# A change to a kernel

A Trainium2 kernel in Tile. Each change is traced through the code before it is run; then its result is given, and at the end why.

## The inputs

From the reference program:

~~~python
D_MODEL = 1024
BATCH = 1
SEQ = 1024
DEPTH = 2
MIX_WIDTH = 2 * D_MODEL
HEAD_DIM = 64
BLOCK = 128
SWA_HEADS = (MIX_WIDTH // 4) // HEAD_DIM
SWA_KV_HEADS = SWA_HEADS // 4
SWA_WINDOW = 128
FOX_HEADS = (MIX_WIDTH // 4) // HEAD_DIM
SSM_HEAD_DIM = 64
SSM_HEADS = (MIX_WIDTH // 2) // SSM_HEAD_DIM
SSM_GROUPS = 2
SSM_STATE = 128
SSM_CONV = 4
SSM_CHUNK = 128
MEM_TOKENS = 256
MEM_HEADS = 4
MEM_HEAD_DIM = D_MODEL // MEM_HEADS
ROPE_THETA = 10000.0
EPS = 1e-6
NEG_INF = -1e30
SWA_W = SWA_HEADS * HEAD_DIM
SWA_KV_W = SWA_KV_HEADS * HEAD_DIM
FOX_W = FOX_HEADS * HEAD_DIM
SSM_W = SSM_HEADS * SSM_HEAD_DIM
SSM_BC_W = SSM_GROUPS * SSM_STATE
SSM_CONV_W = SSM_W + 2 * SSM_BC_W
IN_SPLITS = (SWA_W, SWA_KV_W, SWA_KV_W, SWA_W,
             FOX_W, FOX_W, FOX_W, FOX_HEADS, FOX_W,
             SSM_W, SSM_CONV_W, SSM_HEADS)
IN_W = SWA_W + 2 * SWA_KV_W + SWA_W + 4 * FOX_W + FOX_HEADS + SSM_W + SSM_CONV_W + SSM_HEADS
_drawn_inputs = setup_inputs
def setup_inputs(seed: int = 0) -> dict:
    key = jax.random.key(seed)
    ks = jax.random.split(key, 20)
    f32 = jnp.float32
    def nrm(k, shape, scale):
        return jax.random.normal(k, shape, f32) * scale
    dt0 = jnp.exp(jax.random.uniform(ks[7], (DEPTH, SSM_HEADS), f32, np.log(1e-3), np.log(1e-1)))
    return {
        "x": nrm(ks[0], (BATCH, SEQ, D_MODEL), 1.0),
        "mem": nrm(ks[1], (BATCH, MEM_TOKENS, D_MODEL), 1.0),
        "norm_mix_w": 1.0 + nrm(ks[2], (DEPTH, D_MODEL), 0.02),
        "w_in": nrm(ks[3], (DEPTH, D_MODEL, IN_W), D_MODEL ** -0.5),
        "b_forget": jax.random.uniform(ks[4], (DEPTH, FOX_HEADS), f32, 1.0, 6.0),
        "swa_sinks": nrm(ks[5], (DEPTH, SWA_HEADS), 0.5),
        "conv_w": nrm(ks[6], (DEPTH, SSM_CONV, SSM_CONV_W), SSM_CONV ** -0.5),
        "conv_b": nrm(ks[8], (DEPTH, SSM_CONV_W), 0.02),
        "dt_bias": dt0 + jnp.log(-jnp.expm1(-dt0)),
        "a_log": jnp.log(jax.random.uniform(ks[9], (DEPTH, SSM_HEADS), f32, 1.0, 16.0)),
        "d_skip": 1.0 + nrm(ks[10], (DEPTH, SSM_HEADS), 0.1),
        "ssm_norm_w": 1.0 + nrm(ks[11], (DEPTH, SSM_W), 0.02),
        "w_out": nrm(ks[12], (DEPTH, MIX_WIDTH, D_MODEL), MIX_WIDTH ** -0.5),
        "norm_xq_w": 1.0 + nrm(ks[13], (DEPTH, D_MODEL), 0.02),
        "norm_mem_w": 1.0 + nrm(ks[14], (DEPTH, D_MODEL), 0.02),
        "w_mq": nrm(ks[15], (DEPTH, D_MODEL, D_MODEL), D_MODEL ** -0.5),
        "w_mk": nrm(ks[16], (DEPTH, D_MODEL, D_MODEL), D_MODEL ** -0.5),
        "w_mv": nrm(ks[17], (DEPTH, D_MODEL, D_MODEL), D_MODEL ** -0.5),
        "w_mo": nrm(ks[18], (DEPTH, D_MODEL, D_MODEL), D_MODEL ** -0.5),
        "final_norm_w": 1.0 + nrm(ks[19], (D_MODEL,), 0.02),
    }
def setup_inputs(seed=0):
    import zlib
    import numpy as np
    out = dict(_drawn_inputs(seed))
    spreads = {}
    factors = {'swa_sinks': 8.0,
     'ssm_norm_w': 3.573,
     'norm_xq_w': 8.0,
     'norm_mem_w': 8.0,
     'final_norm_w': 2.837}
    for name, (base, spread) in spreads.items():
        noise = np.random.default_rng([zlib.crc32(name.encode()), seed]).standard_normal(out[name].shape)
        drawn = base * np.exp(spread * noise) if base else spread * noise
        out[name] = __import__('jax').numpy.asarray(drawn.astype(out[name].dtype))
    for name, factor in factors.items():
        out[name] = (out[name] * factor).astype(out[name].dtype)
    return out
~~~

## The kernel

This version passes the check below. Parts that the changes do not touch are left out, as marked.

~~~python
from contextlib import ExitStack
from itertools import chain
import numpy as np
import concourse.bass as bass
from concourse import mybir
F32 = mybir.dt.float32
F32R = mybir.dt.float32r
BF16 = mybir.dt.bfloat16
AF = mybir.ActivationFunctionType
ALU = mybir.AluOpType
AX = mybir.AxisListType
PSUM = bass.MemoryType.PSUM
P = 128
D = 1024
T = 1024
L = 2
KT = D // P
NB = T // P
HALF = 512
MT = 256
EPS = 1e-6
NEG = -1e30
TURN = 2.2
T_QB, T_KB, T_GB, T_QA, T_KA, T_GA, T_XBC = 0, 4, 8, 12, 16, 17, 21
N_FM = 33
LAST = (3, 0)
PIECES = (344, 320, 342, 342, 340)
O_V, O_Z = 24, 664
def f(ap):
    return ap.bitcast(F32)
class Net:
    def __init__(self, ctx, tc, a, out):
# ... lines 33 to 36 left out
        self.ready, self.ratio, self.clock = set(), 1.0, 0.0
        self.alt = 0
        self.nb, self.ntp = 3, 2
    def psum(self):
        return self.tc.tile_pool(name=self.nm("pq"), bufs=1, reuse_waits="tile", space=PSUM)
    def pool(self, name, bufs=2, side=None):
        kw = {} if side is None else {"side": side}
        return self.tc.tile_pool(name=name, bufs=bufs, reuse_waits="tile", **kw)
    def nm(self, s):
        self.n += 1
        return f"{s}_{self.n}"
    def tile(self, pool, shape, dt, tag, bufs=None):
        kw = {} if bufs is None else {"bufs": bufs}
        return pool.tile(shape, dt, tag=tag, name=self.nm(tag), **kw)
    def dma(self, dst, src):
        if dst.dtype == F32R:
            dst, src = f(dst), f(src)
        self.nc.sync.dma_start(dst, src)
    def hi(self, out, in_, scale=None):
        if scale is None:
            self.nc.scalar.copy(out, in_)
        else:
            self.nc.scalar.activation(out, in_, AF.Copy, bias=0.0, scale=scale)
    def lo(self, out, in_, hi, scale=None, eng=None):
        if scale is not None:
# ... lines 62 to 67 stand in the diff
            wp, tag, n = (self.wp, "w", 5) if pool is None else (pool, "x", 3)
            st = self.tile(wp, [P, 512], F32, tag + "st", 3)
            self.dma(st, src[:, s * 512 : (s + 1) * 512])
            if first is not None and s == 0:
                self.dma(first, self.a["memT"][:, 0:2, :])
            hi = self.tile(wp, [P, 512], F32R, tag + "hi", n)
            lo = self.tile(wp, [P, 512], F32R, tag + "lo", n)
            self.hi(hi, st)
            self.lo(lo, st, hi, eng=self.nc.vector if self.alt_w and s or first is not None else self.nc.gpsimd)
            parts.append((hi, lo))
        return parts
    def mm3(self, ps, ahi, alo, bhi, blo, first, last):
        mm = self.nc.tensor.matmul
        mm(ps, ahi, bhi, start=first, stop=False)
        mm(ps, alo, bhi, start=False, stop=False)
        mm(ps, ahi, blo, start=False, stop=last)
    def acc(self):
        return self.tile(self.pp, [P, HALF], F32, "acc", 2)
    def ps(self, tag, bufs=1, n=HALF):
        return self.tile(self.pq, [P, n], F32, tag, bufs)
# ... lines 88 to 97 left out
    def persistent(self):
        tc, ctx = self.tc, self.ctx
        self.pp = ctx.enter_context(tc.tile_pool(name="pp", bufs=2, space=PSUM))
        self.cp = ctx.enter_context(tc.tile_pool(name="cp", bufs=1))
        self.wp = ctx.enter_context(tc.tile_pool(name="wp", bufs=5))
        self.hp = ctx.enter_context(tc.tile_pool(name="hp", bufs=1))
        dr = ctx.enter_context(tc.tile_pool(name="dr", bufs=1, space=bass.MemoryType.DRAM))
        def dram(name, shape, dt=F32):
            return self.tile(dr, shape, dt, name)
# ... lines 107 to 109 left out
        self.vD = dram("v_st", [10, P, NB, P], F32R)
        self.zD = dram("z_st", [NB, P, D])
        self.gD = dram("g_st", [8, P, T])
        self.xsD = dram("xs_st", [NB, P, D + 256])
# ... lines 114 to 116 left out
        self.srD = dram("sr_st", [NB, 4, 32, 512], F32R)
        self.oner = dram("ones_st", [2, T], F32R)
        self.xD = dram("x_st", [KT, P, T])
        self.kDs = [[dram(f"mk{l}_{s}", [P, KT, MT], F32R) for s in ("hi", "lo")] for l in range(L)]
        self.mvDs = [[dram(f"mv{l}_{s}", [P, 2, D], F32R) for s in ("hi", "lo")] for l in range(L)]
    def constants(self):
        nc = self.nc
        self.ones = self.const("ones", [P, P])
        nc.vector.memset(self.ones, 1.0)
        self.onecol = self.const("onecol", [P, 1])
        nc.vector.memset(self.onecol, 1.0 / D)
        self.mhalf = self.const("mhalf", [P, 4])
        nc.scalar.activation(self.mhalf, self.ones[:, :4], AF.Copy, bias=0.0, scale=-0.5)
        self.ident = self.const("ident", [P, P])
    def const(self, name, shape, dt=F32):
        return self.tile(self.cp, shape, dt, name)
    def setup(self):
        nc, a, const = self.nc, self.a, self.const
        self.triu = const("triu", [P, P])
        self.dma(self.triu, a["triu"])
        self.slow = const("slow", [P, P])
        self.dma(self.slow, a["slow"])
# ... lines 139 to 146 stand in the diff
        self.cdec = const("cdec", [P, NB, 16])
        with self.pool("su", 1) as pool:
            nmask = self.tile(pool, [P, P], F32, "nmask")
            self.dma(nmask, a["nmask"])
            nc.vector.tensor_copy(self.nmaskb, nmask)
    def fixed_rows(self):
        nc, a = self.nc, self.a
        with self.pool("fr", 1) as pool:
# ... lines 155 to 164 left out
            for c in range(NB):
                self.dma(self.srD[c].rearrange("b r t -> (b r) t"), zero[:, :512])
            for b in range(4):
                self.dma(self.slD[b, 0:2, :], oner)
                self.dma(self.srD[:, b, 2:10, :].rearrange("c r t -> r c t"), indr[:, None, :].to_broadcast([8, NB, 512]))
# ... lines 170 to 178 left out
    def spread(self, pool, ps, nch, rr):
        nc = self.nc
        with self.tc.high_priority(100):
# ... lines 182 to 186 left out
            B3 = [P, nch, P]
            nc.vector.tensor_tensor(
                out=dg[:, :nch], in0=self.ident[:, None, :].to_broadcast(B3),
                in1=rs[:, :nch, None].to_broadcast(B3), op=ALU.mult,
            )
        self.rs = rs
        yield (self.clock + 5.0,)
        n = nch * P
        pb = self.tp()
        nc.tensor.matmul(pb[:, :n], self.ones, dg[:, :nch].rearrange("p c d -> p (c d)"), start=True, stop=True)
# ... lines 197 to 207 left out
    def normed(self, pool, x, wcol, rr, n, hi, lo):
# ... lines 209 to 213 left out
        self.lo(lo, t[:, :n], hi, eng=nc.gpsimd if self.alt else nc.vector)
    def norm_half(self, pool, xs, accs, w, half):
        yield (self.clock + 3.0,)
        rr = yield from self.rstd(pool, accs, HALF)
        c = slice(half * HALF, (half + 1) * HALF)
        for k in range(KT):
            self.normed(pool, xs[k], w[:, k : k + 1], rr, HALF, self.hhi[:, k, c], self.hlo[:, k, c])
    def load_w(self, pool, src, n, tag):
        t = self.tile(pool, [P, n], F32, tag, 1)
        self.dma(t, src)
        return t
# ... lines 225 to 259 left out
    def proj_half(self, ws, half):
        return (yield from self.proj(ws, slice(half * HALF, (half + 1) * HALF), HALF))
    def proj(self, ws, c, n):
        ps = self.acc()[:, :n]
        for k in range(KT):
            whi, wlo = ws[k // 4]
            s = slice((k % 4) * P, (k % 4 + 1) * P)
            self.mm3(ps, whi[:, s], wlo[:, s], self.hhi[:, k, c], self.hlo[:, k, c], k == 0, k == KT - 1)
            yield 0.64 * n / HALF
        return ps
    def tokmaj(self, l, pools, first, norm):
        nc = self.nc
        mm = nc.tensor.matmul
        W = max(PIECES)
        with self.pool("tm", 2, side="right") as pool:
            self.fdt = self.tile(pool, [P, NB, 24], F32, "fdt", 1)
            ws = {}
            def load(pc):
                n = PIECES[pc]
                hi = self.tile(pool, [P, KT, W], F32R, "tmh")
                lo = self.tile(pool, [P, KT, W], F32R, "tml")
                src = self.a[f"w_tm{pc}"][l]
                for k in range(0, KT, 2):
                    st = self.tile(pool, [P, 2, W], F32, "tms", 3)
                    self.dma(st[:, :, :n], src[:, k : k + 2, :])
                    o = hi[:, k : k + 2, :n]
                    self.hi(o, st[:, :, :n])
                    self.lo(lo[:, k : k + 2, :n], st[:, :, :n], o, eng=nc.gpsimd)
                ws[pc] = (hi, lo)
            def run(pc, c):
                n = PIECES[pc]
                hi, lo = ws[pc]
                ps = self.acc() if c % 2 else self.big()
                cs = slice(c * P, (c + 1) * P)
                for k in range(KT):
                    mm(ps[:, :n], self.hhi[:, k, cs], hi[:, k, :n], start=k == 0, stop=False)
                    mm(ps[:, :n], self.hhi[:, k, cs], lo[:, k, :n], start=False, stop=False)
                    mm(ps[:, :n], self.hlo[:, k, cs], hi[:, k, :n], start=False, stop=k == KT - 1)
                    yield n / 800
                if pc < 2:
# ... lines 300 to 303 left out
                    self.lo(vt[:, :, 1, :], src5, vt[:, :, 0, :])
# ... lines 305 to 310 left out
                else:
                    z0 = sum(PIECES[:pc]) - O_Z
                    zt = self.tile(pool, [P, W], F32, "zt")
                    nc.scalar.activation(zt[:, :n], ps[:, :n], AF.Tanh, scale=0.5)
                    nc.vector.scalar_tensor_tensor(zt[:, :n], zt[:, :n], 1.0, ps[:, :n], ALU.add, ALU.mult)
                    self.dma(self.zD[c, :, z0 : z0 + n], zt[:, :n])
# ... lines 317 to 320 left out
            def gate_z():
                for pc in range(2, len(PIECES)):
                    load(pc)
                    for c in range(NB):
# ... lines 325 to 328 left out
            self.ratio, self.nb, self.alt_w = 0.0, 1, False
# ... lines 330 to 332 left out
                self.fixed_rows()
            self.run(values(1))
            self.weave(self.gates(l), gate_z())
    def gates(self, l):
        nc, a = self.nc, self.a
        with self.pool("gt", 1) as pool:
            W = [P, NB, 24]
            bias = self.load_w(pool, a["fdt_bias"][l], 24, "gbias")
            x = self.tile(pool, W, F32, "gx")
            bb = bias[:, None, :].to_broadcast(W)
            nc.vector.tensor_tensor(out=x, in0=self.fdt, in1=bb, op=ALU.add)
            ab = self.tile(pool, W, F32, "gab")
            nc.scalar.activation(ab, x, AF.Abs)
            e = self.tile(pool, W, F32, "ge")
            nc.scalar.activation(e, ab, AF.Exp, scale=-1.0)
            den = self.tile(pool, W, F32, "gden")
            nc.vector.tensor_scalar(out=den, in0=e, scalar1=2.0, scalar2=None, op0=ALU.add)
            nc.vector.reciprocal(den, den)
            z = self.tile(pool, W, F32, "gz")
            nc.vector.tensor_tensor(out=z, in0=e, in1=den, op=ALU.mult)
            z2 = self.tile(pool, W, F32, "gz2")
            nc.vector.tensor_tensor(out=z2, in0=z, in1=z, op=ALU.mult)
            p = self.tile(pool, W, F32, "gp")
# ... lines 356 to 360 left out
            lf = self.tile(pool, [P, NB, 8], F32, "glf")
            nc.vector.scalar_tensor_tensor(lf, x[:, :, :8], 0.0, p[:, :, :8], ALU.min, ALU.subtract)
            nc.vector.scalar_tensor_tensor(self.dt, x[:, :, 8:], 0.0, p[:, :, 8:], ALU.max, ALU.add)
            yield (self.clock + 16.0,)
            ps = self.big()
            for c in range(NB):
                nc.tensor.matmul(ps[:8, c * P : (c + 1) * P], lf[:, c, :], self.triu, start=True, stop=True)
# ... lines 368 to 370 left out
            for c in range(1, NB):
# ... lines 372 to 377 left out
            self.lo(cr[:, 3, :], cum, cr[:, 2, :])
            nc.vector.tensor_scalar(out=cr[:, 0:2, :], in0=f(cr[:, 2:4, :]), scalar1=-1.0, scalar2=None, op0=ALU.mult)
            self.dma(self.cD, cr)
            an = self.load_w(pool, a["a_log"][l], 16, "gan")
            nc.scalar.activation(an, an, AF.Exp)
            dA = self.tile(pool, [P, NB, 16], F32, "gdA")
            nc.vector.scalar_tensor_tensor(
                dA, self.dt, -1.0, an[:, None, :].to_broadcast([P, NB, 16]), ALU.mult, ALU.mult
            )
            dA2 = dA.rearrange("p c h -> p (c h)")
            for m, dst in ((self.triu, self.E), (self.slow, self.dst), (self.ones, self.cdec)):
                ps = self.tp()
                nc.tensor.matmul(ps[:, :P], m, dA2, start=True, stop=True)
                nc.scalar.activation(dst.rearrange("p c h -> p (c h)"), ps[:, :P], AF.Exp)
                yield 0.2
                yield (self.clock + 1.2,)
            ps = self.big()
            for c in range(NB):
                nc.tensor.matmul(ps[:16, c * P : (c + 1) * P], dA[:, c, :], self.triu, start=True, stop=True)
# ... lines 397 to 399 left out
            self.lo(ar[:, 3, :], ps[:16, :], ar[:, 2, :])
            nc.vector.tensor_scalar(out=ar[:, 0:2, :], in0=f(ar[:, 2:4, :]), scalar1=-1.0, scalar2=None, op0=ALU.mult)
            for b in range(4):
                h4 = slice(4 * b, 4 * b + 4)
# ... lines 404 to 409 left out
    def gate(self, l, t, w, halves=(0, 1)):
        nc = self.nc
        ws = self.wload(self.a["w_fm"][l, w])
        for half in halves:
            c = slice(half * HALF, (half + 1) * HALF)
# ... lines 415 to 422 left out
    def gated_out(self, pool, t, es, half):
        nc = self.nc
        c = slice(half * HALF, (half + 1) * HALF)
        if (t, half) == LAST:
            G = self.gate_last
            nc.vector.scalar_tensor_tensor(G, self.ys[:, c], 0.5, G, ALU.mult, ALU.mult)
            hi, lo = self.early_ys[t]
            self.hi(hi, G)
            self.lo(lo, G, hi)
# ... lines 432 to 436 left out
    def load_ys(self, tiles, order, half):
        for i, t in enumerate(order):
            hi, lo = tiles[t]
            self.dma(f(lo), self.yD[t, :, half * HALF : (half + 1) * HALF])
            self.hi(hi, f(lo))
            self.lo(lo, f(lo), hi, eng=self.nc.gpsimd if i % 2 else self.nc.vector)
# ... lines 443 to 445 left out
    def fox_project(self, l, pool, t):
        a = self.a
        Q1, Q2, K1, K2 = [
            [self.tile(pool, [P, T], F32R, nme, 3) for _ in range(2)] for nme in ("q1", "q2", "k1", "k2")
        ]
        vs = [self.tile(pool, [P, NB, P], F32R, "vs", 2) for _ in range(2)]
# ... lines 452 to 461 left out
        def staged(w, half, scale):
            ps = yield from self.proj_half(w, half)
            st = self.tile(pool, [P, HALF], F32, "stg", 3)
            self.hi(st, ps, scale)
            return st
        for half in range(2):
            c = slice(half * HALF, (half + 1) * HALF)
            st = yield from staged(wq, half, 0.125)
            for e in range(2):
                src = st[64 * e : 64 * e + 64, :]
                self.hi(Q1[e][0:64, c], src)
                self.lo(Q2[e][0:64, c], src, Q1[e][0:64, c])
                self.copy2(Q1[e][64:128, c], f(Q1[e][0:64, c]))
        for half in range(2):
            c = slice(half * HALF, (half + 1) * HALF)
            st = yield from staged(wk, half, None)
# ... lines 478 to 482 left out
    def fox_scores(self, pool, t, e, i):
        nc = self.nc
        mm = nc.tensor.matmul
        Q1, Q2, K1, K2, _ = self.state["fox", t]
# ... lines 487 to 509 left out
    def fox_turn(self, pool, Ps, kb, last):
# ... lines 511 to 525 left out
        self.lo(pl[:, c0:], pt[:, c0:], ph[:, c0:])
        return ph, pl
    def fox_attend(self, l, pool):
        mm = self.nc.tensor.matmul
        rows = [(t, e, i) for t in range(4) for e in range(2) for i in range(NB)]
        probs = {}
        ys = self.ys
        def scores(r):
            if r < len(rows):
# ... lines 535 to 539 left out
                at[r] = self.clock + 2.5 + 0.45 * (i + 1)
        at = {}
        yield from scores(0)
        yield from scores(1)
        for u in range(len(rows) // 2):
# ... lines 545 to 547 left out
            yield (at[2 * u + 1],)
            Ps = [probs.pop(2 * u), probs.pop(2 * u + 1)]
# ... lines 550 to 552 left out
            def pv(kb, p):
                for p_ in p:
                    for d in range(2):
                        o = 2 * (1 - d) * P
                        mm(
# ... lines 558 to 560 left out
            for kb in range(0, nk, 2):
                p = self.fox_turn(pool, Ps, kb, kb == nk - 2)
                t_ = self.clock + TURN
# ... lines 564 to 576 left out
            if i == NB - 2:
                if e == 0:
                    yield f"foxg{t}"
                for half in range(2):
                    self.gated_out(pool, 4 + t, slice(64 * e, 64 * e + 64), half)
    def swa_setup(self, l, pool):
        nc, a = self.nc, self.a
        self.cos = self.tile(pool, [P, T], F32, "k2", 3)
# ... lines 585 to 590 stand in the diff
    def roped(self, pool, w, half, scale):
        nc = self.nc
        c = slice(half * HALF, (half + 1) * HALF)
        ps = yield from self.proj_half(w, half)
        qs = self.tile(pool, [P, HALF], F32, "stg", 3)
# ... lines 596 to 606 left out
    def swa_keys(self, l, pool):
        self.swa_setup(l, pool)
        K1 = [self.tile(pool, [P, T], F32R, "k1", 3) for _ in range(2)]
        vs = [self.tile(pool, [P, NB, P], F32R, "vs", 2) for _ in range(2)]
# ... lines 611 to 614 left out
        for half in range(2):
            c = slice(half * HALF, (half + 1) * HALF)
            kr = yield from self.roped(pool, wk, half, None)
            for g in range(2):
                src = kr[64 * g : 64 * g + 64, :]
                self.hi(K1[g][0:64, c], src)
                self.lo(K1[g][64:128, c], src, K1[g][0:64, c])
    def swa_project(self, l, pool, t):
# ... lines 623 to 628 left out
        for half in range(2):
            c = slice(half * HALF, (half + 1) * HALF)
            qr = yield from self.roped(pool, wq, half, 0.125)
            for e in range(2):
# ... lines 633 to 635 left out
                self.lo(Q2[e][0:64, c], src, Q1[e][0:64, c])
    def swa_scores(self, pool, t, i):
        nc = self.nc
        mm = nc.tensor.matmul
# ... lines 640 to 645 left out
        q = slice(i * P, (i + 1) * P)
        for e in range(2):
            o = S[:, e * 256 : (e + 1) * 256]
            mm(o, Q1[e][:, q], K1[:, k0 : k0 + 256], start=True, stop=False)
            mm(o, Q2[e][0:64, q], K1[0:64, k0 : k0 + 256], start=False, stop=True)
        for e in range(2):
            nc.vector.tensor_tensor_reduce(
                out=Pt[:, e, :], in0=S[:, e * 256 : (e + 1) * 256], in1=self.band[:, min(i, 1), :], scale=1.0,
# ... lines 654 to 665 left out
        nc.gpsimd.tensor_tensor(out=Pt, in0=Pt, in1=mx[:, 5, :, None].to_broadcast([P, 2, 256]), op=ALU.mult)
# ... lines 667 to 680 left out
    def swa_attend(self, l, pool, early):
        mm = self.nc.tensor.matmul
        units = [(t, i) for t in range(4) for i in range(NB)]
        probs, at, pos = {}, {}, {}
# ... lines 685 to 734 left out
    def mixer(self, l):
# ... lines 736 to 743 left out
        at = ats.enter_context(self.pool("at", 2))
        cw = self.conv_setup(l)
        self.ys = self.tile(at, [P, T], F32, "ys", 1)
        cs = [slice(0, HALF), slice(HALF, T)]
# ... lines 748 to 794 left out
        def main():
# ... lines 796 to 809 left out
            self.ratio = 1.45
            with self.pool("sl", 1) as sl:
                yield from self.ssd_scan(l, sl, late)
        self.run(self.noted("fox0", self.fox_project(l, at, 0)))
# ... lines 814 to 832 left out
    def conv_turn(self):
        nc = self.nc
        t, half, th, _ = self.late.pop(0)
# ... lines 836 to 841 left out
    def conv(self, l, wb, t):
# ... lines 843 to 847 left out
        for half in range(2):
            c = slice(half * HALF, (half + 1) * HALF)
# ... lines 850 to 871 left out
            if t < 10:
                self.late.append((t, half, th, self.clock + 9.0))
    def conv_turns(self):
        while self.late and self.late[0][3] < self.clock:
            self.conv_turn()
            yield 0.43
            yield (self.clock + 2.0,)
    def load_bc(self, pool, c):
        bc = self.tile(pool, [P, 4, P], F32, "bc", 1)
        self.dma(bc, self.bcD[:, :, c * P : (c + 1) * P])
        r = self.tile(pool, [P, 512], F32R, "SR", 1)
        self.dma(r, self.srD[c].rearrange("b r t -> (b r) t"))
        return bc, r
    def ssd_scan(self, l, sl, late):
        nc, a = self.nc, self.a
# ... lines 887 to 907 stand in the diff
                mm(
                    df[:, q * HALF : (q + 1) * HALF], SL[o : o + 32, cs], r[o : o + 32, :],
                    start=True, stop=True, tile_position=(o, 0),
                )
            cb = self.ps("pt")
            mm(cb[:, :P], bc[:, g, :], bc[:, 2 + g, :], start=True, stop=True)
            W = self.tile(sl, [P, 8, P], F32, "W", 2)
# ... lines 915 to 921 stand in the diff
            xd = self.tile(sl, B3, F32, "xd", 2)
# ... lines 923 to 951 stand in the diff
                    nc.gpsimd.tensor_tensor(
                        out=new, in0=carry[g], in1=self.cdec[:, c, hs, None].to_broadcast(B3), op=ALU.mult
# ... lines 954 to 960 stand in the diff
                for m in (0, 64):
                    mm(
                        yd[m : m + 64, h * 64 : (h + 1) * 64], W[:, h, m : m + 64], xd[:, h, :],
# ... lines 964 to 970 stand in the diff
            yield 1.2
            at["Y", c] = self.clock
        def finish(c):
            cs = slice(c * P, (c + 1) * P)
            _, _, _, _, ss, Ys = chunks.pop(c)
            if c == 4:
                yield "ab0"
            nc.vector.tensor_tensor(out=ss[:, 2:3], in0=ss[:, 0:1], in1=ss[:, 1:2], op=ALU.add)
            nc.vector.tensor_scalar(out=ss[:, 2:3], in0=ss[:, 2:3], scalar1=1.0 / D, scalar2=EPS, op0=ALU.mult, op1=ALU.add)
            nc.gpsimd.tensor_tensor(out=ss[:, 3:4], in0=ss[:, 2:3], in1=self.mhalf[:, 0:1], op=ALU.pow)
            for q in range(2):
                Y = Ys[q]
                nc.vector.scalar_tensor_tensor(Y, Y, ss[:, 3:4], nw[:, q * HALF : (q + 1) * HALF], ALU.mult, ALU.mult)
            yield (at["Y", c] + 11.0,)
            for q in range(2):
                pt = self.ps("pt")
                for k in range(4):
                    nc.tensor.transpose(pt[:, k * P : (k + 1) * P], Ys[q][:, k * P : (k + 1) * P], self.ident)
                p3 = pt.rearrange("p (k d) -> p k d", d=P)
                o = self.hhi[:, 4 * q : 4 * q + 4, cs]
                self.hi(o, p3)
                self.lo(self.hlo[:, 4 * q : 4 * q + 4, cs], p3, o)
                yield 0.5
                yield (self.clock + TURN,)
            self.ready.add(f"c{c}")
        units = [(c, g) for c in range(NB) for g in range(2)]
        at = {}
        load(0)
        nw = self.load_w(sl, a["ssm_norm_w"][l], D, "snw")
        yield (self.clock + 14.0,)
        nxt = before(0, 0)
        yield 0.7
        at[0, 0] = self.clock + 6.0
        for i, (c, g) in enumerate(units):
            cur = nxt
            if i == 2:
                late()
            if i + 1 < len(units):
                if g == 0 and c + 1 < NB:
                    load(c + 1)
                nxt = before(*units[i + 1])
                yield 0.7
                at[units[i + 1]] = self.clock + 6.0
            yield from after(c, g, *cur)
            if g == 0 and c > 0:
                yield from finish(c - 1)
        yield from finish(NB - 1)
    def memnorm(self, pool, tmp):
        nc = self.nc
        mt = self.mt
        nch = MT // P
        sums = []
        for k in range(0, KT, 2):
            sq = [self.tile(tmp, [P, MT], F32, "msq", 8) for _ in range(2)]
# ... lines 1025 to 1035 left out
        self.mrs = self.const("mrs", [P, nch])
        nc.vector.tensor_copy(self.mrs, self.rs[:, :nch])
    def memw(self, l, pool):
# ... lines 1039 to 1043 left out
        for k in range(KT):
            self.hi(nhi[:, k, :], self.mt[:, k, :], w[:, k : k + 1])
            self.lo(nlo[:, k, :], self.mt[:, k, :], nhi[:, k, :], w[:, k : k + 1])
        return nhi, nlo
    def memkv(self, l, pool, w0):
        nc, a = self.nc, self.a
        mm = nc.tensor.matmul
# ... lines 1051 to 1054 left out
        def keys(t, ps):
# ... lines 1056 to 1060 left out
            self.lo(kl, kf, kh, eng=nc.gpsimd)
            self.dma(self.kDs[l][0][:, t, :], kh)
            self.dma(self.kDs[l][1][:, t, :], kl)
        def values(pc, c, ps):
# ... lines 1065 to 1068 left out
            self.lo(vl, ps, vh, r)
            self.dma(self.mvDs[l][0][:, c, pc * MT : (pc + 1) * MT], vh)
            self.dma(self.mvDs[l][1][:, c, pc * MT : (pc + 1) * MT], vl)
        def put(fn, *args):
            todo.append((fn, args))
            while todo and self.mrr is not None:
                g, b = todo.pop(0)
                g(*b)
        for t in range(KT):
            ws = w0[t] if t < len(w0) else self.wload(a["w_mk"][l, t], (None, pool)[t % 2])
            ps = acc(t)[:, :MT]
            for k in range(KT):
                whi, wlo = ws[k // 4]
                s = slice((k % 4) * P, (k % 4 + 1) * P)
                self.mm3(ps, whi[:, s], wlo[:, s], nhi[:, k, :], nlo[:, k, :], k == 0, k == KT - 1)
# ... lines 1084 to 1088 left out
        for pc in range(4):
            ws = self.wload(a["w_mv"][l, pc, 0]) + self.wload(a["w_mv"][l, pc, 1], pool)
            for c in range(2):
                ps = acc(c)[:, :MT]
                cs = slice(c * P, (c + 1) * P)
                for k in range(KT):
                    whi, wlo = ws[k // 2]
                    s = slice((k % 2) * MT, (k % 2 + 1) * MT)
                    mm(ps, nhi[:, k, cs], whi[:, s], start=k == 0, stop=False)
                    mm(ps, nhi[:, k, cs], wlo[:, s], start=False, stop=False)
                    mm(ps, nlo[:, k, cs], whi[:, s], start=False, stop=k == KT - 1)
                    yield 0.33
                put(values, pc, c, ps)
    def outproj(self, pool, tag, l, half, s, ys, order, xin, after=None, pair=False, last=None):
        a = self.a
        c = slice(half * HALF, (half + 1) * HALF)
        for ms in ((0, 1), 2, 3, 4, 5, 6, 7) if pair else range(KT):
            ms = ms if pair and ms == (0, 1) else (ms,)
            xt, ws, ps = {}, {}, {}
            for m in ms:
                xt[m] = self.tile(pool, [P, HALF], F32, *tag)
# ... lines 1110 to 1125 left out
    def out_c(self, l, half, pool, tag, atag, sq):
# ... lines 1127 to 1130 left out
        def after(m, xt):
            self.sqadd((pool, *sq), accs, xt, m == 0, HALF)
            xs.append(xt)
        ys = [(self.hhi[:, k, c], self.hlo[:, k, c]) for k in range(KT)]
        yield from self.outproj(pool, tag, l, half, 1, ys, range(KT), self.xD, after)
    def tail(self, l, fp):
# ... lines 1137 to 1142 left out
        self.ratio = 0.0
        self.weave(self.norm_half(pool, *self.sums[0], wq, 0), self.out_c(l, 1, pool, ("xt", 10), ("nac", 2), ("nsq", 2)))
        fp.close()
        with self.pool("ma", 2) as ma:
# ... lines 1147 to 1156 left out
            def scores(half, h):
# ... lines 1158 to 1185 left out
                nc.gpsimd.tensor_tensor(out=Pt, in0=Pt, in1=mx[:, 3, :, None].to_broadcast([P, 4, 256]), op=ALU.mult)
                return Pt, vv
            def turn(Pt, k):
# ... lines 1189 to 1194 left out
                self.lo(pl, pt, ph)
                return ph, pl
            def values(half, h, d, vv, pts):
                c = slice(half * HALF, (half + 1) * HALF)
                po = self.pv()
                ds = slice(d * P, (d + 1) * P)
                for k in range(2):
                    self.mm3(po, vv[0][:, k, ds], vv[1][:, k, ds], *pts[k], k == 0, k == 1)
                m = 2 * h + d
                self.hi(self.hhi[:, m, c], po)
                self.lo(self.hlo[:, m, c], po, self.hhi[:, m, c])
            def attend(half):
                nxt = yield from scores(half, 0)
                yield (self.clock + 6.0,)
                for h in range(4):
                    Pt, vv = nxt
                    p0 = turn(Pt, 0)
                    yield 0.43
                    if h < 3:
                        nxt = yield from scores(half, h + 1)
                    else:
                        yield (self.clock + 1.2,)
                    p1 = turn(Pt, 1)
                    yield 0.43
                    yield (self.clock + 1.2,)
# ... lines 1220 to 1223 left out
            def add(half, m, w, xt, accs, c):
                n = c.stop - c.start
                ps = yield from self.proj(w, slice(half * HALF + c.start, half * HALF + c.stop), n)
                nc.vector.tensor_tensor(out=xt[:, c], in0=ps, in1=xt[:, c], op=ALU.add)
                self.sqadd((pool, "nsq", 2), accs[:, c], xt[:, c], m == 0, n)
            def finish(half, tiles):
# ... lines 1230 to 1232 left out
                for m in tiles:
                    xt = self.tile(pool, [P, HALF], F32, "xt", 10)
                    xs.append(xt)
                    self.dma(xt, self.xD[m, :, half * HALF : (half + 1) * HALF])
                    w = self.wload(a["w_mo"][l, m])
                    yield from add(half, m, w, xt, accs, slice(0, HALF))
                    if not last:
                        self.dma(self.xD[m, :, half * HALF : (half + 1) * HALF], xt)
            def close(half, c, lag=3.0):
                xs, accs = self.sums[half]
                yield (self.clock + lag,)
                rr = yield from self.rstd(pool, accs[:, c], c.stop - c.start)
                for m in (0, 2, 1, 3, 5, 4, 6, 7):
# ... lines 1246 to 1249 left out
                        )
                        nc.gpsimd.tensor_tensor(out=x, in0=x, in1=rr, op=ALU.mult)
                    else:
                        nc.vector.scalar_tensor_tensor(x, x, wn[:, m : m + 1], rr, ALU.mult, ALU.mult)
                    o = self.out[m * P : (m + 1) * P, half * HALF + c.start : half * HALF + c.stop]
                    (nc.scalar if m % 2 else nc.sync).dma_start(o, x)
            self.ratio = 0.0
            self.weave(self.norm_half(pool, *self.sums[1], wq, 1), project(0))
            self.ratio = 1.65
            self.weave(attend(0), project(1))
            self.weave(attend(1), finish(0, range(KT)))
            self.ratio = 0.0
            if not last:
                self.weave(self.norm_half(pool, *self.sums[0], wn, 0), finish(1, range(KT)))
                return tl, (), self.norm_half(pool, *self.sums[1], wn, 1)
            self.weave(close(0, slice(0, HALF)), finish(1, range(KT - 1)))
            xs, accs = self.sums[1]
            m = KT - 1
            xt = self.tile(pool, [P, HALF], F32, "xt", 10)
            xs.append(xt)
            self.dma(xt, self.xD[m, :, HALF:])
            w = self.wload(a["w_mo"][l, m])
            q = [slice(0, MT), slice(MT, HALF)]
            self.run(add(1, m, w, xt, accs, q[0]))
            self.weave(close(1, q[0], 1.4), add(1, m, w, xt, accs, q[1]))
# ... lines 1275 to 1289 left out
    def start(self):
# ... lines 1291 to 1305 left out
        def norms():
            yield (self.clock + 3.0,)
            yield from self.memnorm(pool, xp_)
            wn = self.load_w(xp_, a["norm_mix_w"][0], KT, "wn")
            for half in range(2):
                c = slice(half * HALF, (half + 1) * HALF)
                accs = self.tile(xp_, [P, HALF], F32, "nac", 2)
                xs = []
                for m in range(KT):
                    xt = self.tile(xp_, [P, HALF], F32, "xt", 8)
                    self.dma(xt, a["xT"][m, :, c])
                    xs.append(xt)
                    self.sqadd((xp_, "nsq", 3), accs, xt, m == 0, HALF)
                    yield (self.clock + 1.2,)
                if half == 0:
                    self.setup()
                yield (self.clock + 7.0,)
                yield from self.norm_half(xp_, xs, accs, wn, half)
        self.ratio = 0.0
# ... lines 1325 to 1328 left out
def _arrange(i):
# ... lines 1330 to 1334 left out
    def col(w):
        return c(np.swapaxes(w.reshape(w.shape[:-1] + (w.shape[-1] // P, P)), -1, -2))
# ... lines 1337 to 1340 left out
    def rep(w):
        return c(np.broadcast_to(w[:, None, :], (L, P, w.shape[-1])))
# ... lines 1343 to 1399 left out
~~~

## The check

Each version is built for the chip and then run in the instruction-level simulator with its race detector on. The run must end, and the outputs must be finite and agree with the reference within bounds. A version can fail by a data race, a semaphore race, a deadlock, NaN or inf, wrong values, a read of memory that it has not written, or a refusal by the build. The simulator fills memory that was never written with NaN and refuses most reads of bytes that still belong to an earlier tile. Tile gives a tile its slot at its first write; tiles of one tag take their slots in the order in which the code first writes them, while other ready work may be reordered; a deadlock over slots is found when the kernel is built.

## Change 1, to the kernel above

~~~diff
--- before.py
+++ after.py
@@ -62,6 +62,11 @@
             self.nc.vector.scalar_tensor_tensor(out, in_, scale, f(hi), ALU.mult, ALU.subtract)
         else:
             (eng or self.nc.vector).tensor_tensor(out=out, in0=in_, in1=f(hi), op=ALU.subtract)
+    def split(self, pool, x, tag, bufs):
+        hi, lo = (self.tile(pool, list(x.shape), F32R, f"{tag}{n}", bufs) for n in "hl")
+        self.hi(hi, x)
+        self.lo(lo, x, hi)
+        return hi, lo
     def wload(self, src, pool=None, first=None):
         parts = []
         for s in range(2):
@@ -139,8 +144,6 @@
         self.identb = const("identb", [P, P], BF16)
         nc.vector.tensor_copy(self.identb, self.ident)
         self.nmaskb = const("nmaskb", [P, P], BF16)
-        self.band = const("band", [P, 2, 2 * P])
-        self.dma(self.band, a["band"])
         self.dt = const("dt", [P, NB, 16])
         self.E = const("E", [P, NB, 16])
         self.dst = const("dst", [P, NB, 16])
@@ -585,6 +588,8 @@
         self.dma(self.cos, a["cos"])
         self.sin = self.tile(pool, [P, T], F32, "k2", 3)
         self.dma(self.sin, a["sin"])
+        self.band = self.tile(pool, [P, 2, 2 * P], F32, "band", 1)
+        self.dma(self.band, a["band"])
         self.snk = self.load_w(pool, a["sinks"][l], 8, "snk")
         self.nsk = self.tile(pool, [P, 8], F32, "nsk", 1)
         nc.vector.tensor_scalar(out=self.nsk, in0=self.snk, scalar1=-1.0, scalar2=None, op0=ALU.mult)
@@ -887,21 +892,25 @@
         mm = nc.tensor.matmul
         B3 = [P, 8, 64]
         SL, dsk = self.SL, self.dsk
-        carry = [None, None]
+        carry, parts = [None, None], [None, None]
         chunks = {}
         def flat(t):
             return t.rearrange("p h d -> p (h d)")
         def load(c):
-            xc = self.tile(sl, [P, D + 256], F32, "xc", 2)
+            xc = self.tile(sl, [P, D + 256], F32R, "xc", 2)
             self.dma(xc, self.xsD[c])
             bc, r = self.bcs.pop(c, None) or self.load_bc((self.er, sl)[c % 2], c)
-            z = self.tile(sl, [P, D], F32, "z", 2)
-            self.dma(z, self.zD[c])
-            chunks[c] = xc, bc, r, z, self.tile(sl, [P, 4], F32, "ss", 3), []
+            bs = self.tile(sl, [P, 256], F32R, "bs", 1), xc[:, D:]
+            self.hi(bs[0], f(bs[1]))
+            self.lo(bs[1], f(bs[1]), bs[0])
+            cs = self.split(sl, bc[:, 2:4, :].rearrange("p g l -> p (g l)"), "cs", 1)
+            chunks[c] = (bs, cs), f(xc), bc, r, self.tile(sl, [P, 4], F32, "ss", 3), []
         def before(c, g):
             cs = slice(c * P, (c + 1) * P)
             hs = slice(8 * g, 8 * g + 8)
-            xc, bc, r, z, ss, Ys = chunks[c]
+            _, xc, bc, r, ss, Ys = chunks[c]
+            z = self.tile(sl, [P, HALF], F32, "z", 3)
+            self.dma(z, self.zD[c, :, g * HALF : (g + 1) * HALF])
             df = self.ps("df", 1, 1024)
             for q in range(2):
                 o = 32 * (2 * g + q)
@@ -915,7 +924,7 @@
             W2 = W.rearrange("p h l -> p (h l)")
             nc.scalar.activation(W2, df, AF.Relu, scale=-1.0)
             nc.scalar.activation(W2, W2, AF.Exp, scale=-1.0)
-            cbm = self.tile(sl, [P, P], F32, "cbm", 2)
+            cbm = self.tile(sl, [P, P], F32, "cbm", 1)
             nc.vector.tensor_tensor(out=cbm, in0=cb[:, :P], in1=self.triu, op=ALU.mult)
             nc.vector.tensor_tensor(out=W, in0=W, in1=cbm[:, None, :].to_broadcast([P, 8, P]), op=ALU.mult)
             x3 = xc[:, 512 * g : 512 * g + 512].rearrange("p (h d) -> p h d", d=64)
@@ -923,29 +932,33 @@
             nc.gpsimd.tensor_tensor(out=xd, in0=x3, in1=self.dt[:, c, hs, None].to_broadcast(B3), op=ALU.mult)
             xt = None
             if c < NB - 1:
-                xt = self.tile(sl, B3, F32, "sx", 2)
-                nc.gpsimd.tensor_tensor(out=xt, in0=xd, in1=self.dst[:, c, hs, None].to_broadcast(B3), op=ALU.mult)
+                xt = [self.tile(sl, B3, F32R, f"sx{i}", 1) for i in range(2)]
+                xf = f(xt[1])
+                nc.gpsimd.tensor_tensor(out=xf, in0=xd, in1=self.dst[:, c, hs, None].to_broadcast(B3), op=ALU.mult)
+                self.hi(xt[0], xf)
+                self.lo(xt[1], xf, xt[0])
             Y = self.tile(sl, [P, HALF], F32, "Y", 4)
             Yg = Y.rearrange("p (h d) -> p h d", d=64)
             nc.gpsimd.tensor_tensor(out=Yg, in0=x3, in1=dsk[:, hs, None].to_broadcast(B3), op=ALU.mult)
-            return W, xd, xt, Y, Yg
-        def after(c, g, W, xd, xt, Y, Yg):
+            return W, xd, xt, Y, Yg, z
+        def after(c, g, W, xd, xt, Y, Yg, zg):
             hs = slice(8 * g, 8 * g + 8)
-            xc, bc, r, z, ss, Ys = chunks[c]
+            (bs, cs), _, _, _, ss, Ys = chunks[c]
+            gs = slice(g * P, (g + 1) * P)
             if c > 0:
                 yo = self.ps("yo")
-                mm(yo, bc[:, 2 + g, :], flat(carry[g]), start=True, stop=True)
-                t1 = self.tile(sl, B3, F32, "t1", 2)
+                self.mm3(yo, cs[0][:, gs], cs[1][:, gs], *map(flat, parts[g]), True, True)
+                t1 = self.tile(sl, B3, F32, "t1", 1)
                 nc.vector.tensor_tensor(
                     out=t1, in0=yo.rearrange("p (h d) -> p h d", d=64),
                     in1=self.E[:, c, hs, None].to_broadcast(B3), op=ALU.mult,
                 )
                 nc.gpsimd.tensor_tensor(out=Yg, in0=Yg, in1=t1, op=ALU.add)
-                yield 0.9
+                yield 0.65
             if c < NB - 1:
                 st = self.ps("st")
-                mm(st, xc[:, D + g * P : D + (g + 1) * P], flat(xt), start=True, stop=True)
-                new = self.tile(sl, B3, F32, f"ca{g}", 2)
+                self.mm3(st, bs[0][:, gs], bs[1][:, gs], *map(flat, xt), True, True)
+                new = self.tile(sl, B3, F32, f"ca{g}", 1)
                 if c == 0:
                     nc.scalar.copy(flat(new), st)
                 else:
@@ -954,7 +967,9 @@
                     )
                     nc.vector.tensor_tensor(out=flat(new), in0=flat(new), in1=st, op=ALU.add)
                 carry[g] = new
-                yield 0.9
+                if c < NB - 1:
+                    parts[g] = self.split(sl, new, f"cp{g}", 1)
+                yield 0.65
             yield (at[c, g],)
             yd = self.ps("yd")
             for h in range(8):
@@ -964,7 +979,6 @@
                         start=True, stop=True, tile_position=(0, m),
                     )
             nc.vector.tensor_tensor(out=Y, in0=yd, in1=Y, op=ALU.add)
-            zg = z[:, 512 * g : 512 * g + 512]
             nc.vector.scalar_tensor_tensor(Y, Y, 0.5, zg, ALU.mult, ALU.mult)
             nc.scalar.activation(zg, Y, AF.Square, accum_out=ss[:, g : g + 1])
             Ys.append(Y)
~~~

### Trace

1. The hunks in order:
- `split` is new: two F32R tiles of x's shape, tags `{tag}h` and `{tag}l`, written by `hi` (ScalarE) and `lo` (VectorE by default).
- `setup`: the `band` constant and its DMA are removed.
- `swa_setup`: `band` becomes a tile of the passed pool, tag "band", 1 slot, [P, 2, 256], with its DMA.
- `ssd_scan.load`: `xc` becomes F32R. `bs` has one new tile (tag "bs", 1 slot, [P, 256]) plus `xc[:, D:]` as its low part. `cs` comes from `split`, tags "csh"/"csl", 1 slot each. The whole-chunk `z` goes.
- `before`: `z` per unit, [P, 512], 3 slots; `cbm` 2 to 1; `sx` becomes "sx0"/"sx1", 1 slot each; `z` is returned.
- `after`: the two state matmuls become `mm3` triples; `t1` 2 to 1; `ca{g}` 2 to 1; new "cp{g}h"/"cp{g}l", 1 slot each; the slice `zg` of `z` goes.

2. `split` shapes. For `cs`, x is `bc[:, 2:4, :].rearrange("p g l -> p (g l)")`, [128, 256]. For the carry, x is [128, 8, 64]. `hi` writes the rounded copy and `lo` writes x minus `f(hi)`. Operands are all SBUF and 4-byte, legal for both engines. Both parts are written before any matmul names them.

3. `band`. Its printed reader is `in1=self.band[:, min(i, 1), :]` in `swa_scores`. Does every layer write it first? `swa_keys` begins with `self.swa_setup(l, pool)`, which loads it beside `cos` and `sin`. The keys precede scores in the data flow, although the exact call in `mixer` is left out. The shape matches the old constant. With `swa_setup` run per layer, nothing printed reads the name earlier.

4. `xc` as F32R. `self.dma(xc, self.xsD[c])` goes through `if dst.dtype == F32R: dst, src = f(dst), f(src)`, so full fp32 bits are copied. The chunk stores `f(xc)`, so `x3` stays fp32. For B: `self.hi(bs[0], f(bs[1]))` reads columns 1024..1279 and `self.lo(bs[1], f(bs[1]), bs[0])` rewrites them in place, same elements and same pattern. `x3` reads columns 512g..512g+511, at most 1023, so it never meets the overwritten columns. Closed.

5. "bs" and "cs" with one slot. In the loop at i=0 (unit (0,0)), `load(1)` is traced before `after(0,0)` and `after(0,1)`, which read chunk 0's `bs`. Is that a cycle? The first write of chunk 1's `bs[0]` waits for the release of chunk 0's, which waits for the `st` matmuls of (0,0) and (0,1). Those need `xt` of (0,0) and (0,1), built from chunk 0's `xc`, `dt` and `dst`. Neither needs chunk 1's `bs`. `before(0,1)` reads `xc`, `bc`, `r` of chunk 0 only. Other ready work may be scheduled past the blocked copy, so this costs overlap and no cycle. The `cs` case is the same: its last chunk 0 reader would be in `after(0,*)`, but c = 0 skips `yo`; for c = 3, `after(3,1)` reads it and does not need chunk 4's `cs`.

6. "sx0"/"sx1" with one slot. `before` of unit i+1 is traced ahead of `after` of unit i. The new `xf` write (into sx1) waits for the `mm3` of unit i, which does not need that write. Inside one unit, `xf` is written, `hi` reads it into sx0, and `lo` subtracts in place. Both old tiles are read by the same triple, so no crossing wait arises. For c = 7, `xt` stays None and `after` does not touch it.

7. `z`, 3 slots. Unit i's `z` is read in `after(i)`, last by `nc.scalar.activation(zg, Y, AF.Square, ...)`; unit i+1's `z` is requested before that. Two are live, three slots serve. Columns are g*512..g*512+511 of `zD[c]`, the same as the old slice. The call `after(c, g, *cur)` passes six values to W, xd, xt, Y, Yg, zg: the count matches `return W, xd, xt, Y, Yg, z`.

8. The tuple in `chunks`: (bs, cs), f(xc), bc, r, ss, Ys, six entries. `before` unpacks `_, xc, bc, r, ss, Ys`. `after` unpacks `(bs, cs), _, _, _, ss, Ys`. `finish` unpacks `_, _, _, _, ss, Ys`. All agree. Inside `before`, the slice `cs` is local and separate.

9. The matmul triples. `self.mm3(yo, cs[0][:, gs], cs[1][:, gs], *map(flat, parts[g]), True, True)` gives start on the first, stop on the last, into one 512-column fp32 bank. The stationary operands are [128, 128] and the moving ones [128, 512]. The Trainium skill's PSUM page makes the first matmul clear the bits and the rest add, which the triple does. The dropped term is lo times lo. Closed.

10. `parts[g]`, one slot per tag. At c = 1 `after(1,g)` reads the parts made at c = 0 in `yo`, then makes new ones after `new` is complete. The readers of the old ones are traced earlier and do not depend on the new ones. Closed.

11. `ca{g}`, now one slot. The lines are `new = self.tile(sl, B3, F32, f"ca{g}", 1)`, then for c = 0 `nc.scalar.copy(flat(new), st)`, else the untouched `nc.gpsimd.tensor_tensor(out=new, in0=carry[g], in1=self.cdec[:, c, hs, None].to_broadcast(B3), op=ALU.mult)`.
- c = 0, g = 0: the tile takes the only slot of "ca0"; `carry[0] = new`; `split` reads it.
- c = 1, g = 0: a second "ca0" tile is made. Its first write is the GpSimd multiply. It needs the slot, still held by the c = 0 tile.
- The c = 0 tile is released only when all its accessors are past. Those are the `split` reads and this same multiply, through `in0=carry[g]`.

12. Could something lift that wait? `yo` reads `parts[g]` now and no longer `carry[g]`, so that reader is gone, but the multiply remains a reader. `new` is a separate tile object from `carry[g]`, so this is not an in-place write to one tile. No other instruction writes `new` earlier: the VectorE add `in0=flat(new)` follows the multiply. `nc.gpsimd.tensor_tensor` cannot start without the address of `new`, and the slot cannot be freed before it has run. With two slots, the c = 1 tile took the second slot and the c = 2 tile took the first after the c = 1 multiply. With one slot the instruction waits on itself. The same holds for "ca1". No reordering helps, since both ends of the cycle are one instruction.

13. `t1` and `cbm` with one slot. Each has one writer and one later reader (`Yg` add, `W` multiply) inside its own unit, and no instruction reads one while writing the next. Closed.

14. Space. The scan pool changes per partition by +1 KiB (bs), +2 (cs), -2 (z), -0.5 (cbm), 0 (sx), -2 (t1), -4 (ca), +8 (cp), about +2.5 KiB. `band` only moves 2 KiB between pools. The total cannot be formed because many tiles are in left-out lines.

15. Weighing. Step 12 is a certain self-wait at c = 1, g = 0 on every schedule, met when slots are assigned during the build. Steps 5 and 6 leave only lost overlap. A space refusal is possible but nothing printed shows it. The forecast is a deadlock over the single "ca0" slot.

Verdict before the run: it deadlocks (chance of passing: 4 in 100).

### Result

The version deadlocked.

~~~text
DeadlockException: Deadlock detected!
Tile bc_2000_10219 (needed by I-10220, InstDMACopy from kernel.py::54) is waiting for a slot of tag 'bc' of pool 'er' (bufs=1); all of that tag's slots are held by bc_1878_9702.
Tile SR_2001_10221 (needed by I-10222, InstDMACopy from kernel.py::54) is waiting for a slot of tag 'SR' of pool 'er' (bufs=1); all of that tag's slots are held by SR_1879_9704.
Tile ca0_1896_9747 (needed by I-9748, InstTensorTensor from kernel.py::965) is waiting for a slot of tag 'ca0' of pool 'sl' (bufs=1); all of that tag's slots are held by ca0_1851_9557.
Tile xc_1934_9950 (needed by I-9951, InstDMACopy from kernel.py::54) is waiting for a slot of tag 'xc' of pool 'sl' (bufs=2); all of that tag's slots are held by xc_1834_9517, xc_1877_9700.
Tile bc_2065_10486 (needed by I-10487, InstDMACopy from kernel.py::54) is waiting for a slot of tag 'bc' of pool 'sl' (bufs=1); all of that tag's slots are held by bc_1935_9952.
Tile SR_2066_10488 (needed by I-10489, InstDMACopy from kernel.py::54) is waiting for a slot of tag 'SR' of pool 'sl' (bufs=1); all of that tag's slots are held by SR_1936_9954.
Tile ca1_1930_9923 (needed by I-9924, InstTensorTensor from kernel.py::965) is waiting for a slot of tag 'ca1' of pool 'sl' (bufs=1); all of that tag's slots are held by ca1_1873_9650.
Tile y0_2144_10794 (needed by I-10795, InstDMACopy from kernel.py::54) is waiting for a slot of tag 'y0' of pool 'ab' (bufs=8); all of that tag's slots are held by y0_1779_9345, y0_1781_9347, y0_1783_9349, y0_1785_9351, y0_1787_9353, y0_1789_9355, y0_1791_9357, y0_1793_9359.
Tile bs_1880_9706 (needed by I-9707, InstTensorCopy from kernel.py::57) is waiting for a slot of tag 'bs' of pool 'sl' (bufs=1); all of that tag's slots are held by bs_1837_9523.
Tile z_1983_10157 (needed by I-10158, InstDMACopy from kernel.py::54) is waiting for a slot of tag 'z' of pool 'sl' (bufs=3); all of that tag's slots are held by z_1884_9714, z_1918_9890, z_1941_9964.
[cut]
~~~

## Trying a fix

Step 12 found this: ca0_1896, needed by I-9748 at line 965, waits for ca0_1851, which the same multiply reads; ca1_1930, I-9924 and ca1_1873 repeat it. The other listed waits are likely downstream; the message is cut. Updating the carry in place keeps one slot per tag.

~~~diff
--- before.py
+++ after.py
@@ -959,5 +959,5 @@
                 st = self.ps("st")
                 self.mm3(st, bs[0][:, gs], bs[1][:, gs], *map(flat, xt), True, True)
-                new = self.tile(sl, B3, F32, f"ca{g}", 1)
+                new = self.tile(sl, B3, F32, f"ca{g}", 1) if c == 0 else carry[g]
                 if c == 0:
                     nc.scalar.copy(flat(new), st)
~~~

Each carry now takes its slot once, at c = 0; the later multiply reads and writes the same elements, and waits only for the earlier `split` reads, so the self-wait is gone. The matmuls read `parts[g]`, which remain separate. No space is added, whereas a second slot would cost 4 KiB over both tags. A space refusal from the 8 KiB of parts, or a fault in left-out lines, remains possible. Chance of passing: 84 in 100.

The patched version was refused by the build.

~~~text
DOES NOT COMPILE: [INTERNAL_ERROR] [NCC_INLA001] Unhandled exception with message: === BIR verification failed ===
Reason: Instruction output is consumed by FP32r matmult I-9556 but is not rounded to FP32r
Instruction: I-9512
Opcode: TensorTensor
Instruction Source: (TensorTensor: I-9512)Source Kernel "kernel:"File "kernel.py",line 937
Output index: 0
Argument AP:
Access Pattern: [[512,128],[1,512]]
Offset: 0
Memory Location: {sx1_1832_9511}@SB<0,151872>(128x2048)#Internal DebugInfo: <sx1_1832_9511||[128, 8, 64]>
[cut]
~~~

### A second try, on top of the first

The slot deadlock is gone; the build now refuses something it hid. The message, cut at the end, names I-9512, a TensorTensor at line 937 that writes sx1_1832_9511 and whose output FP32r matmul I-9556 consumes unrounded. The change's `xf = f(xt[1])` lets GpSimd write the product in F32; `lo` later rewrites the tile rounded, yet the verifier still counts the first writer. Writing it as F32R would round the product before `lo` takes the remainder. The repair can hold the full product in an F32 tile that no FP32r matmul names. The tag "t1" has that shape and adds no slot. In the printed change, `bs` also goes in place, but its full-precision writer is a DMA, as in `load_ys`, and `split` reads separate F32 tiles.

~~~diff
--- before.py
+++ after.py
@@ -934,5 +934,5 @@
             if c < NB - 1:
                 xt = [self.tile(sl, B3, F32R, f"sx{i}", 1) for i in range(2)]
-                xf = f(xt[1])
+                xf = self.tile(sl, B3, F32, "t1", 1)
                 nc.gpsimd.tensor_tensor(out=xf, in0=xd, in1=self.dst[:, c, hs, None].to_broadcast(B3), op=ALU.mult)
                 self.hi(xt[0], xf)
~~~

Both sx tiles now get only F32R writes from `hi` and `lo`. Space and slot counts stay the same. The new risk is sharing "t1": unit i+1's product comes before unit i's `t1` and may wait for unit i's `st` matmuls, but those do not need unit i's `t1`, so no cycle closes. A further verifier complaint about the DMA-filled `xc`, or a fault in left-out lines, remains possible. Chance of passing: 83 in 100.

The patched version passed the check.

The run confirms that both refusals are gone with one slot for each carry tag; it was not run on a chip. The carry edit cures the deadlock. The staging edit only satisfies a build rule and changes no value: `lo` already rounded what the matmul read. The second forecast says that unit i+1's product may wait for unit i's `st` matmuls. With the product in "t1", it is the writes of `hi` and `lo` into sx0 and sx1 that wait for them, and unit i's `t1` then waits for those two to have read the product; no cycle closes, as the forecast said. The first forecast's "waits only for the earlier `split` reads" is too narrow: the multiply also needs the previous carry's last write. No run tested the second edit alone.

## Why change 1 failed

The deciding rule comes from the check's slot rule and the code: a tile gets its slot at its first write, and a tile still to be read keeps its slot. Before the change, two slots let the old and the new carry coexist.

A second rule comes from the build's message in the tries: an output that an engine computes and that an FP32r matmul consumes has to be rounded to FP32r. The verifier applied it to the first write of the tile although `lo` rewrites every element before the matmul. Before the change `sx` was plain F32 and fed a plain F32 matmul, so no rounding was asked of it.

On a chip. The build stops while the instructions are being ordered, so no program exists and nothing reaches a chip.

The trace in hindsight. Steps 11 and 12 decided the verdict, and the message confirms both tags. Step 6 looked at the slots of sx0 and sx1 and passed over the F32 write into a tile that an FP32r matmul consumes, so step 15 was wrong that steps 5 and 6 leave only lost overlap; the build refused that write once the deadlock was gone. Step 9 closed the triples without asking whether every write to their operands was rounded. Step 7 calls the Square activation the last read of `z`, but that instruction reads `Y` and writes `zg`; the slot count stands, since it is still the last access. The 2.5 KiB of step 14 recounts as 1 + 2 - 2 - 0.5 - 2 - 4 + 8. Step 3 rested on left-out lines of `mixer`, and step 14 left the total open; the patched version passed with `band` where the change put it and with the same space. It also keeps the single slots and the places of `bs`, `cs` and the `cp{g}` parts, which bears out steps 5 and 10 that they close no cycle.

To carry over. When a tag is cut to one slot, look for a reader of the previous tile that also writes the next tile of the tag, or that depends on that write; such a pair deadlocks on one slot, and two slots cure it, or an in-place update of a single tile where the old value is not needed afterwards. When a matmul operand becomes FP32r, check every compute write into its tile, and stage a full-precision value that an engine computes in a separate F32 tile.
